# A change to a kernel

A Trainium2 kernel in raw Bass. Each change is traced through the code before it is run; then its result is given, and at the end why.

## The inputs

From the reference program:

~~~python
D_MODEL = 1024
BATCH = 1
SEQ = 512
DEPTH = 2
DEC_BATCH = 1
DEC_SEQ = 64
PAST_LEN = 256
CHUNK = 64
Q_BLOCK = 128
ROPE_THETA = 10000.0
NORM_EPS = 1e-6
NEG_INF = -1e30
A_HEADS = 8
A_D_NOPE = 64
A_D_ROPE = 32
A_D_QK = A_D_NOPE + A_D_ROPE
A_D_V = 64
A_D_CQ = 256
A_D_C = 128
A_COLS = A_D_CQ + A_D_C + A_D_ROPE
B_HEADS = 8
B_HD = 64
B_WIDTH = B_HEADS * B_HD
B_W_LORA = 64
B_A_LORA = 64
B_G_LORA = 128
B_PROJ = 3 * B_WIDTH + B_W_LORA + B_A_LORA + B_G_LORA
B_LN_EPS = 64e-5
C_HEADS = 8
C_KV_HEADS = 2
C_HD = 64
C_IDX_HEADS = 8
C_IDX_D = 64
C_TOPK = 256
C_COLS = C_HEADS * C_HD + 2 * C_KV_HEADS * C_HD + C_IDX_HEADS * C_IDX_D + C_IDX_D + C_IDX_HEADS
D_GROUPS = 4
D_WIDTH = 512
D_SPAN = 128
D_COLS = 2 * D_WIDTH
PEER_HEADS = 8
PEER_N_KEYS = 128
PEER_N_EXPERTS = PEER_N_KEYS * PEER_N_KEYS
PEER_DK = 128
PEER_TOPK = 16
PEER_BLOCK = 128
L0_IN = A_COLS + B_PROJ
L1_IN = C_COLS + D_COLS
L0_OUT_IN = A_HEADS * A_D_V + B_WIDTH
L1_OUT_IN = C_HEADS * C_HD + D_WIDTH
~~~

The reference program's inputs, by name, type and shape:

~~~text
x_prompt: float32 [1, 512, 1024]
x_sample: float32 [1, 64, 1024]
cache_a_ckv: float32 [1, 256, 128]
cache_a_krope: float32 [1, 256, 32]
state_b_wkv: float32 [1, 8, 64, 64]
state_b_shift: float32 [1, 1792]
cache_c_k: float32 [1, 256, 2, 64]
cache_c_v: float32 [1, 256, 2, 64]
cache_c_kidx: float32 [1, 256, 64]
l0_norm_mix: float32 [1024]
l0_w_in: float32 [1024, 2208]
a_q_norm: float32 [256]
a_w_uq: float32 [256, 768]
a_kv_norm: float32 [128]
a_w_ukv: float32 [128, 1024]
a_q_gain: float32 [96]
a_k_gain: float32 [96]
b_mu: float32 [1792]
b_w0: float32 [512]
b_w2: float32 [64, 512]
b_a0: float32 [512]
b_a2: float32 [64, 512]
b_g2: float32 [128, 512]
b_kk: float32 [512]
b_ka: float32 [512]
b_rk: float32 [8, 64]
b_ln_g: float32 [512]
b_ln_b: float32 [512]
l0_w_out: float32 [1024, 1024]
l0_norm_ffn: float32 [1024]
l0_peer_wq: float32 [1024, 1024]
l0_peer_keys: float32 [8, 2, 128, 64]
l0_peer_u: float32 [16384, 1024]
l0_peer_v: float32 [16384, 1024]
l1_norm_mix: float32 [1024]
l1_w_in: float32 [1024, 2376]
c_q_gain: float32 [64]
c_k_gain: float32 [64]
c_kidx_gain: float32 [64]
d_ln_g: float32 [512]
d_ln_b: float32 [512]
d_ws: float32 [4, 128, 128]
d_bs: float32 [4, 128]
l1_w_out: float32 [1024, 1024]
l1_norm_ffn: float32 [1024]
l1_peer_wq: float32 [1024, 1024]
l1_peer_keys: float32 [8, 2, 128, 64]
l1_peer_u: float32 [16384, 1024]
l1_peer_v: float32 [16384, 1024]
~~~

## The kernel

This version passes the check below. Parts that the changes do not touch are left out, as marked.

~~~python
from contextlib import ExitStack
import numpy as np
import concourse.bass as bass
from concourse import mybir
P = 128
F32 = mybir.dt.float32
U32 = mybir.dt.uint32
ALU = mybir.AluOpType
ACT = mybir.ActivationFunctionType
AX = mybir.AxisListType
D = 1024
KD = D // P
SEQ, DEC, PAST = 512, 64, 256
NT = 5
TOK = SEQ + DEC
# ... lines 16 to 19 left out
AH, ANOPE, AROPE, AQK, AV = 8, 64, 32, 96, 64
ACQ, AC = 256, 128
ACOLS = ACQ + AC + AROPE
BH, BHD, BW = 8, 64, 512
BT = 14
BPROJ = BT * P
BLN_EPS = 64e-5
DECAY = float(np.exp(-0.5))
CHK = 64
NCH = TOK // CHK
CH_, CKV, CHD = 8, 2, 64
CCOLS = 1352
DW = 512
NK = 128
PH, PK = 8, 16
# ... lines 35 to 39 left out
class Signal:
    def __init__(self, handle):
        self.h, self.base = handle, 0
    def at(self, n):
        return self.base + n
    def end(self, n):
        self.base += n
# ... lines 47 to 49 left out
    def add(self, ins):
        ins.then_inc(self.s.h, 1)
        self.n += 1
# ... lines 53 to 56 left out
class Roots:
# ... lines 58 to 74 left out
    def end(self):
        self.asked.end(self.n), self.done.end(self.n)
class Room:
    def __init__(self, flat):
        self.flat, self.at = flat, 0
    def take(self, *shape):
        n = int(np.prod(shape))
        v = self.flat[:, self.at:self.at + n]
        self.at += n
        assert self.at <= self.flat.shape[1]
        if len(shape) == 1:
            return v
        names = "abcd"[:len(shape)]
        return v.rearrange(f"p ({' '.join(names)}) -> p {' '.join(names)}", **dict(zip(names[1:], shape[1:])))
OWN = 3 * (CCOLS + 2 * DW) + 4096 + D + 83
SIDE = OWN - 2 * NT * 512
def encoder(nc, io):
    ctx = ExitStack()
    with ctx:
        def sb(stack, name, shape, dt=F32):
            return stack.enter_context(nc.sbuf_tensor(name, shape, dt))
        names = {}
        def sig(name):
            if name not in names:
                names[name] = Signal(ctx.enter_context(nc.semaphore(name)))
            return names[name]
        pairs = [ctx.enter_context(nc.psum_tensor(f"banks{i}", [P, 1024], F32)) for i in range(4)]
        bank = [pairs[i // 2][:, 512 * (i % 2):512 * (i % 2) + 512] for i in range(8)]
        X = sb(ctx, "X", [P, NT, D])
        IDN = sb(ctx, "IDN", [P, 130])
        ident = IDN[:, 0:128]
        Roots.half = IDN[:, 128:129]
        own = sb(ctx, "own", [P, OWN])
        ring = sb(ctx, "ring", [P, RING, 2 * D])
        wide = ring[:, :, :].rearrange("p r n -> p (r n)")
        side = own[:, 0:SIDE]
        done = Room(own[:, SIDE:])
# ... lines 112 to 117 stand in the diff
        def load_x(eng):
            for t in range(4):
                eng.dma_start(X[:, t, :], io["x_prompt"][0, t * P:(t + 1) * P, :]).then_inc(loaded.h, 16)
            eng.dma_start(X[0:DEC, 4, :], io["x_sample"][0]).then_inc(loaded.h, 16)
        def norm(stack, tag, gain, src_load, XN, XT, more_loads=None, place=None):
            with ExitStack() as st:
# ... lines 124 to 126 left out
                xz, sq, xn, tr, ev = (sig(n) for n in ("x_zeroed", "squares", "normed", "transposed", "evacuated"))
                nload = [0]
                roots = Roots(sig)
                with nc.Block() as block:
                    @block.sync
                    def _(sp):
                        sp.dma_start(gB[:, 0:D], gain.partition_broadcast(P)).then_inc(loaded.h, 16)
                        nload[0] += 1
                        if src_load:
                            load_x(sp)
                            nload[0] += 5
                            sp.dma_start(CST[:, :], io["cst"]).then_inc(loaded.h, 16)
                            sp.dma_start(IDN[:, :], io["idn"]).then_inc(loaded.h, 16)
# ... lines 140 to 143 left out
                    def _(act):
                        act.wait_ge(loaded.h, loaded.at(16 * nload[0]))
                        if src_load:
                            act.wait_ge(xz.h, xz.at(1))
                        for t in range(NT):
                            act.activation(junk[:, :], X[:, t, :], ACT.Square,
                                           accum_out=ss[:, t:t + 1]).then_inc(sq.h, 1)
                            act.wait_ge(sq.h, sq.base + t + 1)
                        for t in range(NT):
                            for b in range(2):
                                act.wait_ge(tr.h, tr.at(2 * t + b + 1))
                                act.activation(XT[:, 4 * b:4 * b + 4, t * P:(t + 1) * P],
                                               bank[(2 * t + b) % 4][:, :].rearrange("p (k n) -> p k n", k=4),
                                               ACT.Copy).then_inc(ev.h, 1)
                    @block.vector
                    def _(dve):
                        if src_load:
                            dve.memset(X[DEC:P, 4, :], 0.0).then_inc(xz.h, 1)
                        dve.wait_ge(loaded.h, loaded.at(16 * nload[0]))
                        asked = []
                        def mean(t):
                            dve.wait_ge(sq.h, sq.at(t + 1))
# ... lines 166 to 194 left out
        def attention(tag, rows, QT, key_of, V_of, SEL, scale, OUT, prefetch=None):
            with ExitStack() as st:
# ... lines 197 to 208 left out
                with nc.Block() as block:
# ... lines 210 to 251 left out
                    def _(dve):
# ... lines 253 to 262 left out
                        def finish(u):
                            h, j = units[u]
                            dve.wait_ge(ex.h, ex.at(u + 1))
                            dve.reciprocal(rden[:, u % 2, :], den[:, u % 3, :]).then_inc(rd.h, 1)
# ... lines 267 to 279 left out
                    def _(act):
# ... lines 281 to 289 left out
                        def copy(u):
# ... lines 291 to 295 left out
                            act.activation(ET[:, u % 2, 0:n], bank[3 + u % 2][:, 0:n], ACT.Copy).then_inc(pt.h, 1)
# ... lines 297 to 301 left out
                for s in every:
                    s.end(N)
        SH = sb(lo, "SH", [P, 3, BT])
        l0 = ExitStack()
        PA = sb(l0, "PA", [P, NT, ACOLS])
        PB = sb(l0, "PB", [P, BT, 2 + TOK])
        w_loaded = [sig(f"weights_loaded{i}") for i in range(4)]
        with ExitStack() as st:
            XT = sb(st, "XT", [P, KD, PADT])
            by, big = Room(side), Room(wide)
            W = [(by if i == 3 else big).take(KD, n) for i, n in enumerate((ACOLS, 640, 640, BPROJ - 1280))]
# ... lines 313 to 318 stand in the diff
            mm_, ev = sig("products"), sig("evacuated")
            border = sig("borders")
            with nc.Block() as block:
                @block.sync
                def _(sp):
                    sp.dma_start(SH[:, 0, :], io["shift_t"]).then_inc(border.h, 16)
                    sp.wait_ge(border.h, border.at(48))
                    sp.dma_start(io["out_b_shift_p"], SH[:, 1, :]).then_inc(stored.h, 16)
                    sp.dma_start(io["out_b_shift_s"], SH[:, 2, :]).then_inc(stored.h, 16)
                    sp.wait_ge(stored.h, stored.at(32))
# ... lines 329 to 353 left out
                def _(act):
                    n = 0
                    for t in range(NT):
                        act.wait_ge(mm_.h, mm_.at(n + 1))
                        act.activation(PA[:, t, :], bank[n % 4][:, 0:ACOLS], ACT.Copy).then_inc(ev.h, 1)
                        n += 1
                    for f in range(BT):
                        for a, b, o in ((0, SEQ, 1), (SEQ, TOK, 2)):
                            act.wait_ge(mm_.h, mm_.at(n + 1))
                            act.activation(PB[:, f, a + o:b + o], bank[n % 4][:, 0:b - a], ACT.Copy).then_inc(ev.h, 1)
                            n += 1
                @block.vector
                def _(dve):
                    dve.memset(PB[:, :, 0:1], 0.0)
                    dve.wait_ge(border.h, border.at(16))
                    dve.tensor_copy(PB[:, :, 1 + SEQ], SH[:, 0, :])
                    dve.wait_ge(ev.h, ev.at(NT + 2 * BT))
                    dve.tensor_copy(SH[:, 1, :], PB[:, :, SEQ]).then_inc(border.h, 16)
                    dve.tensor_copy(SH[:, 2, :], PB[:, :, TOK + 1]).then_inc(border.h, 16)
            for s in w_loaded:
# ... lines 374 to 380 stand in the diff
def mla(nc, io, sb, sig, bank, ident, wide, side, PA, OC, attention):
    st = ExitStack()
    big, by = Room(wide), Room(side)
    QT, KT = big.take(AH, PADT), big.take(AH, KT7 * P)
    V, MSK = by.take(KT7, AH, AV), by.take(NT, 512)
    loaded, stored, dve_chain = sig("loaded"), sig("stored"), sig("dve_chain")
    with ExitStack() as s2:
        gq, gc, gains = by.take(ACQ), by.take(AC), by.take(2, AQK)
        wuq, wukv, CQT = big.take(2, AH * AQK), big.take(AH * (ANOPE + AV)), big.take(2, PADT)
        LT = sb(s2, "LT", [P, KT7 * P])
        KRC = sb(s2, "KRC", [P, 2, AROPE])
        RT = sb(s2, "RT", [P, KT7, 32])
        CN = sb(s2, "CN", [P, NT, ACQ + AC])
        ss = sb(s2, "ssA", [P, 2, NT])
        junk = sb(s2, "junkA", [P, ACQ])
# ... lines 396 to 400 left out
        sq, cn, tr, ev = sig("squares"), sig("normed"), sig("transposed"), sig("evacuated")
# ... lines 402 to 408 left out
        with nc.Block() as block:
            @block.sync
            def _(sp):
# ... lines 412 to 416 left out
                ):
                    sp.dma_start(dst, src).then_inc(gl.h, 16)
# ... lines 419 to 424 left out
                ):
                    sp.dma_start(dst, src).then_inc(loaded.h, 16)
                sp.dma_start(MSK[:, :, :], io["mask"]).then_inc(ml.h, 16)
                sp.wait_ge(cn.h, cn.at(2 * NT))
                for t in range(4):
                    sp.dma_start(io["out_a_ckv_p"][0, t * P:(t + 1) * P, :], CN[:, t, ACQ:]).then_inc(stored.h, 16)
                    sp.dma_start(io["out_a_krope_p"][0, t * P:(t + 1) * P, :], PA[:, t, ACQ + AC:]).then_inc(stored.h, 16)
                sp.dma_start(io["out_a_ckv_s"][0], CN[0:DEC, 4, ACQ:]).then_inc(stored.h, 16)
                sp.dma_start(io["out_a_krope_s"][0], PA[0:DEC, 4, ACQ + AC:]).then_inc(stored.h, 16)
                sp.wait_ge(ml.h, ml.at(16))
                sp.wait_ge(stored.h, stored.at(160))
            @block.scalar
            def _(act):
                for t in range(NT):
                    act.activation(junk[:, :], PA[:, t, 0:ACQ], ACT.Square, accum_out=ss[:, 0, t:t + 1]).then_inc(sq.h, 1)
                    act.wait_ge(sq.h, sq.base + 2 * t + 1)
                    act.activation(junk[:, 0:AC], PA[:, t, ACQ:ACQ + AC], ACT.Square,
                                   accum_out=ss[:, 1, t:t + 1]).then_inc(sq.h, 1)
                    act.wait_ge(sq.h, sq.base + 2 * t + 2)
                for t in range(NT):
                    act.wait_ge(tr.h, tr.at(t + 1))
                    b = bank[t % 2]
                    act.activation(CQT[:, :, t * P:(t + 1) * P], b[:, 0:256].rearrange("p (k n) -> p k n", k=2),
                                   ACT.Copy).then_inc(ev.h, 1)
                    kt = t if t < 4 else 6
                    act.activation(LT[:, kt * P:(kt + 1) * P], b[:, 256:384], ACT.Copy).then_inc(ev.h, 1)
                def take(u):
                    kind, t, kt = units[u]
                    act.wait_ge(up.h, up.at(u + 1))
                    if u >= 3:
                        act.wait_ge(t2.h, t2.at(u - 2))
                    for b in range(2):
                        src = bank[2 * (u % 2) + b]
                        y = Y[:, u % 3, 4 * b:4 * b + 4, :]
                        if kind == "q":
                            ins = act.activation(y, src[:, 0:384].rearrange("p (h n) -> p h n", h=4), ACT.Copy)
                        else:
                            s4 = src[:, :].rearrange("p (h n) -> p h n", h=4)
                            act.activation(y[:, :, 0:ANOPE], s4[:, :, 0:ANOPE], ACT.Copy)
                            ins = act.activation(V[:, t, 4 * b:4 * b + 4, :], s4[:, :, ANOPE:], ACT.Copy)
                    ins.then_inc(cp.h, 1)
                def give(u):
                    kind, t, kt = units[u]
                    act.wait_ge(t2.h, t2.at(u + 1))
                    dst = QT if kind == "q" else KT
                    for b in range(2):
                        act.activation(dst[0:AQK, 4 * b:4 * b + 4, t * P:(t + 1) * P],
                                       bank[4 + 2 * (u % 2) + b][0:AQK, :].rearrange("p (h n) -> p h n", h=4),
                                       ACT.Copy).then_inc(e2.h, 1)
                act.wait_ge(loaded.h, loaded.at(16 * NL))
# ... lines 475 to 481 left out
            def _(dve):
                ch = Chain(dve, dve_chain)
                dve.wait_ge(gl.h, gl.at(64))
                dve.wait_ge(sq.h, sq.at(2 * NT))
# ... lines 486 to 492 left out
                def squares(u):
                    kind, t, kt = units[u]
# ... lines 495 to 504 left out
                dve.wait_ge(loaded.h, loaded.at(16 * NL))
# ... lines 506 to 522 left out
            def _(pe):
# ... lines 524 to 530 left out
                def lift(u):
                    kind, t, kt = units[u]
                    if u >= 2:
                        pe.wait_ge(cp.h, cp.at(u - 1))
                    for b in range(2):
                        dst = bank[2 * (u % 2) + b]
# ... lines 537 to 545 left out
                pe.wait_ge(loaded.h, loaded.at(16 * NL))
# ... lines 547 to 564 left out
def square_heads(dve, ch, y, sq, hs):
    ch(dve.tensor_tensor(sq, y, y, ALU.mult))
    ch(dve.tensor_reduce(hs, sq, AX.X, ALU.add))
def mean_heads(dve, hs, width):
    return dve.tensor_scalar(hs, hs, 1.0 / width, EPS, ALU.mult, ALU.add)
def rotate(dve, ch, y, cs, rc, rs, heads, half, done):
# ... lines 571 to 573 left out
    for a in range(2):
        ch.add(dve.tensor_tensor(rc[:, :, a, :], y4[:, :, a, :], cos.broadcast_to([P, heads, half]), ALU.mult))
        (ch if a else ch.add)(dve.tensor_tensor(rs[:, :, a, :], y4[:, :, 1 - a, :],
                                                sin.broadcast_to([P, heads, half]), ALU.mult))
    ch.add(dve.tensor_tensor(y4[:, :, 0, :], rc[:, :, 0, :], rs[:, :, 0, :], ALU.subtract))
    ins = dve.tensor_tensor(y4[:, :, 1, :], rc[:, :, 1, :], rs[:, :, 1, :], ALU.add)
    if done is None:
        ch(ins)
# ... lines 582 to 588 stand in the diff
    stackI = CST[:, 768:832]
    scanm = CST[:, 832:1408]
    loaded, stored, dve_chain = sig("loaded"), sig("stored"), sig("dve_chain")
    st = ExitStack()
    big, by = Room(wide), Room(side)
    AR, KB, VC = big.take(NCH, 4, 2, P), big.take(NCH, 4, P), big.take(NCH, 4, 64)
    BB = by.take(NCH, 4, P)
    AF = PA[:, :, :].rearrange("p t n -> p (t n)")
# ... lines 597 to 625 stand in the diff
                pool.memset(AR[:, :, :, :, :], 0.0).then_inc(zc.h, 1)
                pool.memset(BB[:, :, :, :], 0.0).then_inc(zc.h, 1)
                pool.memset(KB[:, :, :, :], 0.0).then_inc(zc.h, 1)
                pool.memset(VB[:, :, :], 0.0).then_inc(zc.h, 1)
# ... lines 630 to 706 stand in the diff
                    if p >= 2:
                        act.wait_ge(d5.h, d5.at(2 * (p - 1)))
                    for i, (dst, col) in enumerate(((T0, V_W0), (T3, V_A0))):
                        act.activation(dst[:, 0:512], bank[2 * i][:, :], ACT.Sigmoid, bias=BV[:, col + p:col + p + 1])
                        act.activation(dst[:, 512:], bank[2 * i + 1][:, 0:64], ACT.Sigmoid,
# ... lines 712 to 727 stand in the diff
                    act.activation(VC[:, 8, p, :], bank[7][:, 0:64], ACT.Copy).then_inc(vcp.h, 1)
            @block.tensor
            def _(pe):
                def lora(p):
                    w = slice(p * P, (p + 1) * P)
                    if p >= 1:
                        pe.wait_ge(zg.h, zg.at(3 * p))
                    for i, (lhs, rhs) in enumerate(((W2A[:, 0, w], LW), (W2A[:, 1, w], LW), (G2[:, w], LG))):
# ... lines 736 to 751 stand in the diff
                    pe.wait_ge(vb.h, vb.at(2 * p + 2))
                    pe.wait_ge(d5.h, d5.at(2 * p + 2))
                    for c in range(NCH):
# ... lines 755 to 765 stand in the diff
        cut = lambda buf, n, first=0: [buf[:, first + 512 * i:first + 512 * i + 512] for i in range(n)]
        doubles = lambda buf, first: buf[:, first:first + 1024].rearrange("p (q a n) -> p q a n", q=4, a=2)
        more = cut(MORE, 13) + cut(side, 5, by.at) + cut(CST, 1, 832)
        lanes = [(XF, 2560, cut(XF, 1, 4608) + more[0:9]),
                 (PF, 0, cut(PF, 10, 2048)),
                 (AF, 0, more[9:])]
        class Work:
            def __init__(self, lane):
                buf, first, slabs = lanes[lane]
                self.M1 = doubles(buf, first)
                self.M2 = doubles(buf, first + 1024)
# ... lines 777 to 792 left out
        st_sig, y_sig = sig("state_stored"), sig("y_blocks")
# ... lines 794 to 807 left out
        def pe_stage(pe, c, k):
# ... lines 809 to 831 left out
            elif k == 6:
                four(pe, b[0], w.D4, w.D4T)
                for p in range(4):
                    m = pe.transpose(b[1][:, p * P:(p + 1) * P], KB[:, c, p, :], ident)
            elif k == 7:
                m = four(pe, b[0], w.D8T, w.W2)
            elif k == 8:
                for p in range(4):
                    m = pe.transpose(b[1][:, p * P:(p + 1) * P], w.W1[:, p, :], ident)
            elif k == 9:
                m = four(pe, b[0], w.O, w.WT)
            elif k == 10:
                m = four(pe, b[1], w.NT, w.W1)
            elif k in (11, 12):
                m = four(pe, b[(k + 1) % 2], w.NT, w.W2)
            elif k == 13:
# ... lines 848 to 854 stand in the diff
                    m = pe.matmul(o, w.M2[:, p, 0, :], VC[:, c, p, :], start=False, stop=True)
            elif k == 14:
                m = four(pe, b[1], w.W2, TMP, 64)
            elif k == 15:
                for p in range(4):
                    o = b[1][:, p * 64:(p + 1) * 64]
# ... lines 861 to 863 left out
                    pe.matmul(o, AR[:, c, p, 1, :], ST[:, p, :], start=True, stop=False)
# ... lines 865 to 883 left out
        def dve_stage(dve, ch, c, k):
# ... lines 885 to 923 left out
            elif k == 15:
                ch(tt(ST[:, :, :], v64(b[1]), ST[:, :, :], ALU.add))
                tt(ST[:, :, :], ST[:, :, :], PC[:, c, :].unsqueeze(2).broadcast_to([P, 4, 64]),
                   ALU.mult).then_inc(st_sig.h, 1)
                ch(dve.tensor_reduce(ys[:, 0, :], v64(b[0]), AX.X, ALU.add))
                ch(dve.tensor_scalar(ys[:, 0, :], ys[:, 0, :], 1.0 / BHD, None, ALU.mult))
                tt(w.YC, v64(b[0]), ys[:, 0, :].unsqueeze(2).broadcast_to([P, 4, 64]),
                   ALU.subtract).then_inc(taken[lane].h, 2)
# ... lines 932 to 936 left out
            else:
                for p in range(4):
                    ins = dve.tensor_scalar(w.YQ[:, p, :], b[1][:, p * 64:(p + 1) * 64], BV[:, V_LG + p:V_LG + p + 1],
                                            BV[:, V_LB + p:V_LB + p + 1], ALU.mult, ALU.add)
# ... lines 941 to 944 left out
                o = OBT[:, :, c * 64:c * 64 + 64]
                ch(tt(o, o, w.YQ, ALU.add))
                ch(tt(o, o, G[:, :, c * 64:c * 64 + 64], ALU.mult))
                return
            ins.then_inc(taken[lane].h, parts)
        zs = sig("state_zeroed")
        wl = [sig(f"weights_loaded{i}") for i in range(2)]
        first_out = Room(wide).take(KD, D)
# ... lines 953 to 959 stand in the diff
                           made[(last - 1) % LANES].at(count(last - 1, 15) + 1))
                sp.wait_ge(stored.h, stored.at(16))
                sp.dma_start(ST[:, :, :], io["wkv_t"]).then_inc(loaded.h, 16)
                wv = io["l0_w_out"].rearrange("(k p) n -> p k n", p=P)
                for i in (1, 0):
                    k = slice(4 * i, 4 * i + 4)
                    sp.dma_start(first_out[:, k, :], wv[:, k, :]).then_inc(wl[i].h, 16)
                sp.wait_ge(st_sig.h, st_sig.at(NCH))
                sp.dma_start(io["out_b_wkv_s"], ST[:, :, :]).then_inc(stored.h, 16)
                sp.wait_ge(stored.h, stored.at(32))
            @block.tensor
            def _(pe):
                pe.wait_ge(zs.h, zs.at(2))
# ... lines 973 to 979 left out
            def _(pool):
                for c in range(NCH):
                    roots.give(pool, c, ys[:, 1, :])
            @block.vector
            def _(dve):
                ch = Chain(dve, dve_chain)
                dve.memset(ST[:, :, :], 0.0).then_inc(zs.h, 1)
# ... lines 987 to 996 stand in the diff
        for lane in range(LANES):
# ... lines 998 to 1004 stand in the diff
GROUPS = [(j, h) for j, (layer, t) in enumerate(PASSES) for h in range(4 if t == 4 else PH)]
NG = len(GROUPS)
S_ALL = NG * SLOTS
ENDS = [SLOTS * (1 + max(g for g in range(NG) if GROUPS[g][0] == j)) for j in range(len(PASSES))]
def of_slot(s):
    return PASSES[GROUPS[s // SLOTS][0]]
# ... lines 1011 to 1022 left out
class Experts:
    def __init__(self, io, sig, bank, ident, X, XN, QP, KB, ring, take):
        self.io, self.bank, self.ident = io, bank, ident
        self.X, self.XN, self.QP, self.KB, self.ring = X, XN, QP, KB, ring
# ... lines 1027 to 1031 left out
        self.OH, self.SEL, self.EF = take([2, PK, PK]), take([2, PK]), take([PK])
# ... lines 1033 to 1040 left out
        self.v_tensor, self.v_vector, self.summed = sig("v_on_tensor"), sig("v_on_vector"), sig("sums_added")
# ... lines 1042 to 1056 left out
    def act_copy(self, act, g):
# ... lines 1058 to 1060 left out
        act.activation(self.SC.rearrange("p a n -> p (a n)"), self.bank[0][:, 0:2 * NK],
                       ACT.Copy).then_inc(self.copied.h, 1)
    def act_exp(self, act, g):
        act.wait_ge(self.best.h, g + 1)
        act.activation(self.GX, self.BS, ACT.Exp, bias=self.NM, accum_out=self.GS[:, 0:1]).then_inc(self.exped.h, 1)
    def dve_route(self, dve, ch, g):
        SC, SW, TS, TI, TF, CA, CW, BS, BP, BQ, BF, OH, SEL, GS = (
# ... lines 1068 to 1169 left out
    def dve_sum(self, dve, j):
# ... lines 1171 to 1175 left out
        for half in range(2):
            q = slice(512 * half, 512 * half + 512)
            dve.tensor_tensor(self.X[0:n, t, q], self.bank[1 + half][0:n, :], self.X[0:n, t, q],
                              ALU.add).then_inc(self.summed.h, 1)
    def act_pair(self, act, s):
# ... lines 1181 to 1187 left out
        for i in range(2):
            act.activation(self.WG[:, par, k + i:k + i + 1], self.HG[:, par, k + i:k + i + 1], ACT.Copy,
                           scale=self.GT[:, g % 3, k + i:k + i + 1]).then_inc(self.weights.h, 1)
        on, cols = (self.FOLD, DEC) if of_slot(s)[1] == 4 else (self.ident, P)
        for i in range(2):
# ... lines 1193 to 1198 left out
            act.activation(self.DG[:, n % 4, 0:cols], on, ACT.Copy,
                           scale=self.WG[:, par, k + i:k + i + 1]).then_inc(self.diagonals.h, 1)
    def pe_weigh(self, pe, s):
# ... lines 1202 to 1206 left out
        first, final = (next(i for i in order if not on_vector(i)) for order in (tile, reversed(tile)))
# ... lines 1208 to 1242 left out
class Layer1:
    def __init__(self, io, sig, banks, ident, X, XN, QP, experts, own, keep, tiles, base, plan, before):
        self.io, self.banks, self.ident, self.X, self.XN, self.QP, self.ex = io, banks, ident, X, XN, QP, experts
        self.tiles, self.before, self.nt = tiles, before, len(tiles)
# ... lines 1247 to 1252 left out
        at = [0]
# ... lines 1254 to 1259 left out
        self.PC = cut(own, nt * CCOLS, [nt, CCOLS])
# ... lines 1261 to 1264 left out
        at[0] = 3 * (CCOLS + 2 * DW)
# ... lines 1266 to 1286 left out
        self.S, self.E = pair(xn, 0), pair(xn, 2 * big)
# ... lines 1288 to 1393 left out
        self.end = self.todo["act"][-1][0]
# ... lines 1395 to 1397 left out
        self.at = {}
# ... lines 1399 to 1414 left out
    def slab(self, pe, s):
        sl = (self.sl0, self.sl1)[s % 2]
# ... lines 1417 to 1420 left out
        io, nt, b = self.io, self.nt, self.banks
# ... lines 1422 to 1477 left out
    def pe(self, pe, kind, *key):
        b, ident, nt = self.banks, self.ident, self.nt
# ... lines 1480 to 1566 left out
    def act(self, act, kind, *key):
# ... lines 1568 to 1577 left out
        elif kind == "xt":
            w, i, half = key
            src = b.get(act, self.at["turn", w, i, half]).rearrange("p (k n) -> p k n", k=4)
            if w == 0:
                dst = self.QP[:, self.tiles[i], 4 * half:4 * half + 4, :]
            else:
                act.wait_ge(self.st.h, self.st.at(self.stores()))
                dst = self.XQ[:, 4 * half:4 * half + 4, i * P:(i + 1) * P]
# ... lines 1586 to 1596 left out
        elif kind == "heads":
# ... lines 1598 to 1607 left out
            else:
                kt, ikt, c = (self.KT, self.IKT, t) if t < 4 else (self.KTs, self.IKTs, 2)
# ... lines 1610 to 1833 left out
class Layer0:
    def __init__(self, io, sig, banks, ident, X, XN, QP, experts, side, late, OC, OBT, plan):
        self.io, self.banks, self.ident, self.X, self.XN, self.QP, self.ex = io, banks, ident, X, XN, QP, experts
        self.OC, self.OBT, self.before = OC, OBT, None
# ... lines 1838 to 1849 left out
        self.sq, self.mn, self.rt, self.xn, self.sl0, self.sl1, self.hs_, self.xd, self.qz = (span(n) for n in counts)
# ... lines 1851 to 1884 left out
        self.at = {}
# ... lines 1886 to 1895 left out
    def slab(self, pe, s):
        sl = (self.sl0, self.sl1)[s % 2]
# ... lines 1898 to 1914 left out
    def pe(self, pe, kind, *key):
        b, ident = self.banks, self.ident
# ... lines 1917 to 2015 left out
def tail(nc, io, sb, sig, bank, ident, half, X, own, ring, OC, OBT):
    st = ExitStack()
    XN = sb(st, "XN", [P, NT, D])
    QP = sb(st, "QP", [P, NT, PH, P])
    KB = sb(st, "KY", [P, PH + 1, 2 * NK])
    keep = sb(st, "keep", [P, 2048 + 512 + 4 + NT * 64 + 3 * CHD])
# ... lines 2022 to 2025 left out
    xl, tr, ot, mm_, ad, sq, mn, rt, xn, xt, qm, ev = (sig(n) for n in (
# ... lines 2027 to 2029 left out
    stored, xz = sig("outputs_stored"), sig("x_zeroed")
    k0 = keep[:, :]
    KT = k0[:, 0:1024].rearrange("p (a n) -> p a n", a=2)
    IKT = k0[:, 1024:1536]
# ... lines 2034 to 2039 left out
    def take(shape, dt=F32):
        named[0] += 1
        v = sb(st, f"route{named[0]}", [P] + shape, dt)
        return v[tuple(slice(None) for _ in range(len(shape) + 1))]
# ... lines 2044 to 2299 left out
    ins = {k: a[k] for k in _AS_THEY_ARE}
# ... lines 2301 to 2314 left out
    arrays, io = {}, {}
# ... lines 2316 to 2318 left out
        io[name] = nc.dram_tensor(f"in_{name}", v.shape, mybir.dt.from_np(v.dtype), kind="ExternalInput").ap()
# ... lines 2320 to 2324 left out
    for name, _ in _OUTS:
# ... lines 2326 to 2332 left out
~~~

## The check

Each version is built for the chip and then run in the instruction-level simulator with its race detector on. The run must end, and the outputs must be finite and agree with the reference within bounds. A version can fail by a data race, a semaphore race, a deadlock, NaN or inf, wrong values, a read of memory that it has not written, or a refusal by the build. The simulator fills memory that was never written with NaN and refuses most reads of bytes that still belong to an earlier tile. The race detector takes semaphore waits and drains, with what follows from them, as order. Queue order serves between TensorE's matmuls and transposes, except in the row-tile case below; on another engine it does not order a compute instruction's write after an earlier compute instruction's read, whatever the distance. It also counts as data races, when nothing orders them, two engines on one PSUM bank and 32-partition quadrant, reads included; two matmuls from different row tiles of one tiling mode into one bank and quadrant; and two Pool instructions in which different Q7 cores both read or both write the same 16 partitions, the cores being counted from each operand's start partition. A wait on an engine's compute instruction covers its earlier compute instructions. Most reads of SBUF or PSUM bytes last written under another tensor's name are refused, padding included.

## Change 1, to the kernel above

~~~diff
--- before.py
+++ after.py
@@ -112,6 +112,8 @@
         OC, OBT = done.take(NT, 512), done.take(4, PADT)
         lo = ExitStack()
         CST = sb(lo, "CST", [P, 1408])
+        BV = sb(lo, "BV", [P, V_MU + BT])
+        bv = sig("vectors_loaded")
         dve_chain = sig("dve_chain")
         loaded = sig("loaded")
         stored = sig("stored")
@@ -313,6 +315,7 @@
             wv = io["l0_w_in"].rearrange("(k p) n -> p k n", p=P)
             CW = [(0, ACOLS), (ACOLS, ACOLS + 640), (ACOLS + 640, ACOLS + 1280), (ACOLS + 1280, ACOLS + BPROJ)]
             def load_w(sp):
+                sp.dma_start(BV[:, :], io["bvec"]).then_inc(bv.h, 16)
                 for i, (a, b) in enumerate(CW):
                     sp.dma_start(W[i], wv[:, :, a:b]).then_inc(w_loaded[i].h, 16)
             norm(st, "a", io["l0_norm_mix"], True, X, XT, load_w, place=by.take)
@@ -374,7 +377,7 @@
                 s.end(16)
             mm_.end(NT + 2 * BT), ev.end(NT + 2 * BT), border.end(48), stored.end(32)
         mla(nc, io, sb, sig, bank, ident, wide, side, PA, OC, attention)
-        rwkv(nc, io, sb, sig, bank, CST, IDN, wide, side, PA, PB, OBT, X)
+        rwkv(nc, io, sb, sig, bank, CST, BV, IDN, wide, side, PA, PB, OBT, X)
         l0.close()
         lo.close()
         tail(nc, io, sb, sig, bank, ident, IDN[:, 128:129], X, own, ring, OC, OBT)
@@ -582,7 +585,7 @@
     else:
         ins.then_inc(done.h, 1)
 V_W0, V_A0, V_KK, V_KA, V_RK, V_LG, V_LB, V_MU = 0, 4, 8, 12, 16, 20, 24, 28
-def rwkv(nc, io, sb, sig, bank, CST, IDN, wide, side, PA, PB, OBT, X):
+def rwkv(nc, io, sb, sig, bank, CST, BV, IDN, wide, side, PA, PB, OBT, X):
     ident, eps = IDN[:, 0:128], IDN[:, 129:130]
     onesbd, maskSI, mask16, maskO, mask16L = (
         CST[:, 0:128], CST[:, 128:384], CST[:, 384:512], CST[:, 512:640], CST[:, 640:768])
@@ -597,29 +600,43 @@
     PC = sb(st, "PCe", [P, NCH, 4])
     XV = X[:, :, :].rearrange("p t d -> p (t d)").rearrange("p (s n) -> p s n", s=8)
     G = XV[:, 0:4, :]
+    PF = PB[:, :, :].rearrange("p f n -> p (f n)")
     with ExitStack() as s2:
         XS = sb(s2, "XS", [P, 8, TOK])
         here, more = Room(side[:, by.at:]), Room(AF)
         W2A, VB = here.take(2, BW), here.take(NCH, P)
-        BV, oka = here.take(V_MU + BT), here.take(4)
+        oka, omu, SEL = here.take(4), here.take(BT), here.take(40)
         G2 = sb(s2, "G2", [P, BW])
         T3N = sb(s2, "T3N", [P, TOK])
-        T4, T5, T0N = (more.take(TOK) for _ in range(3))
+        T4 = more.take(NCH, CHK + 1)
+        T5, T0N = more.take(TOK), more.take(TOK)
         T1, T2 = XV[:, 4, 0:TOK], XV[:, 5, 0:TOK]
-        T0S, T3S = (XV[:, 6, 0:TOK], T0N[:, :]), (XV[:, 7, 0:TOK], T3N[:, :])
-        LW, LG = XS[:, 6, :], XS[:, 7, :]
-        sh, tn, za, zg, zc, d1, e1, d2, sp1, d4, sp2, d5, vb, vm, vcp = (sig(n) for n in (
-            "shifted", "lora_in", "lora_out", "gates_taken", "zeroed", "summed", "exps", "kk_squared", "kk_sums",
-            "bonus_in", "bonus_sums", "bonus_done", "v_blocks", "v_turned", "v_copied"))
-        rt = sig("kk_norms")
+        T0S, T3S = (XV[:, 6, 0:TOK], T0N), (XV[:, 7, 0:TOK], T3N[:, :])
+        KN, RIN = PB[:, 12, 0:TOK], PB[0:8, 13, 0:TOK]
+        SELT = PB[0:8, 4, 0:512]
+        LW, LG = OBT[:, 2, 0:TOK], OBT[:, 3, 0:TOK]
+        chunks = lambda x: x.rearrange("p (c n) -> p c n", c=NCH)
+        KF, RF, VF = 4, 0, 8
+        slots = {12: LW, 13: LG}
+        slots |= {KF + p: XS[:, p, :] for p in range(4)}
+        slots |= {RF + p: XS[:, 4 + p % 2, :] for p in range(4)}
+        slots |= {VF + p: XS[:, 6 + p % 2, :] for p in range(4)}
+        mixed = [12, 13, 4, 5, 6, 7] + [f + p for p in range(4) for f in (RF, VF)]
+        bv = sig("vectors_loaded")
+        om, fs, sh, ks, tn, za, zg, zc = (sig(n) for n in (
+            "mix_ready", "scaled", "shifted", "k_shifted", "lora_in", "lora_out", "gates_taken", "zeroed"))
+        sl, stt, stc, d2, sp1, rt, ri, bc, kt = (sig(n) for n in (
+            "heads_marked", "marks_turned", "marks_copied", "kk_squared", "kk_sums", "kk_norms", "norms_inverted",
+            "norms_spread", "kk_taken"))
+        d1, e1, d4, sp2, d5, vb, vm, vcp = (sig(n) for n in (
+            "summed", "exps", "bonus_in", "bonus_sums", "bonus_done", "v_blocks", "v_turned", "v_copied"))
         with nc.Block() as block:
             @block.sync
             def _(sp):
                 sp.wait_ge(zc.h, zc.at(1))
-                for dst, src in ((W2A[0:64, 0, :], io["b_w2"]), (W2A[64:P, 1, :], io["b_a2"]), (G2[:, :], io["b_g2"]),
-                                 (BV[:, :], io["bvec"])):
+                for dst, src in ((W2A[0:64, 0, :], io["b_w2"]), (W2A[64:P, 1, :], io["b_a2"]), (G2[:, :], io["b_g2"])):
                     sp.dma_start(dst, src).then_inc(loaded.h, 16)
-                sp.wait_ge(loaded.h, loaded.at(64))
+                sp.wait_ge(loaded.h, loaded.at(48))
             @block.gpsimd
             def _(pool):
                 pool.memset(W2A[:, :, :], 0.0).then_inc(zc.h, 1)
@@ -630,77 +647,78 @@
             @block.vector
             def _(dve):
                 ch = Chain(dve, dve_chain)
-                def shift(slot, ft):
-                    x = XS[:, slot, :]
-                    ch.add(dve.tensor_tensor(x[:, 0:SEQ], PB[:, ft, 0:SEQ], PB[:, ft, 1:SEQ + 1], ALU.subtract))
-                    ch(dve.tensor_tensor(x[:, SEQ:], PB[:, ft, SEQ + 1:TOK + 1], PB[:, ft, SEQ + 2:], ALU.subtract))
-                    mu = BV[:, V_MU + ft:V_MU + ft + 1]
-                    ch.add(dve.scalar_tensor_tensor(x[:, 0:SEQ], x[:, 0:SEQ], mu, PB[:, ft, 1:SEQ + 1], ALU.mult, ALU.add))
-                    ch(dve.scalar_tensor_tensor(x[:, SEQ:], x[:, SEQ:], mu, PB[:, ft, SEQ + 2:], ALU.mult, ALU.add))
-                def blocks(dst, in0, in1, scalar=None):
+                def shift(f):
+                    x = slots[f]
+                    dve.wait_ge(fs.h, fs.at(2 * mixed.index(f) + 2))
+                    mu = BV[:, V_MU + f:V_MU + f + 1]
+                    ch.add(dve.scalar_tensor_tensor(x[:, 0:SEQ], PB[:, f, 0:SEQ], mu, x[:, 0:SEQ], ALU.mult, ALU.add))
+                    return dve.scalar_tensor_tensor(x[:, SEQ:], PB[:, f, SEQ + 1:TOK + 1], mu, x[:, SEQ:], ALU.mult, ALU.add)
+                def blocks(dst, a, b, scalar=None):
                     for h in range(2):
                         q = slice(64 * h, 64 * h + 64)
                         o = dst[q, :, 64 * h:64 * h + 64]
-                        a = in0[q, :].rearrange("p (c n) -> p c n", c=NCH)
-                        b = in1[q, :].rearrange("p (c n) -> p c n", c=NCH)
                         if scalar is None:
-                            ch.add(dve.tensor_tensor(o, a, b, ALU.mult))
+                            ch.add(dve.tensor_tensor(o, a[q], b[q], ALU.mult))
                         else:
-                            ch.add(dve.scalar_tensor_tensor(o, a, scalar, b, ALU.mult, ALU.mult))
-                dve.wait_ge(loaded.h, loaded.at(64))
-                def ahead(i, p):
-                    if p < 4:
-                        shift(3 * (p % 2) + i, 4 * i + p)
-                shift(6, 12)
-                shift(7, 13)
-                dve.engine_nop().then_inc(sh.h, 1)
-                ch(dve.tensor_scalar(oka[:, :], BV[:, V_KA:V_KA + 4], -1.0, 1.0, ALU.mult, ALU.add))
-                for i in range(3):
-                    ahead(i, 0)
+                            ch.add(dve.scalar_tensor_tensor(o, a[q], scalar, b[q], ALU.mult, ALU.mult))
+                dve.wait_ge(bv.h, bv.at(16))
+                dve.tensor_scalar(omu, BV[:, V_MU:V_MU + BT], -1.0, 1.0, ALU.mult, ALU.add).then_inc(om.h, 1)
+                dve.tensor_scalar(oka, BV[:, V_KA:V_KA + 4], -1.0, 1.0, ALU.mult, ALU.add).then_inc(om.h, 1)
+                ch(dve.memset(SEL, 0.0))
+                for h in range(2):
+                    dve.tensor_copy(SEL[:, h::10], onesbd[:, 64 * h:64 * h + 1].broadcast_to([P, 4])).then_inc(sl.h, 1)
+                for f in (12, 13):
+                    shift(f).then_inc(sh.h, 1)
                 for p in range(4):
-                    R, K, V = (XS[:, 3 * (p % 2) + i, :] for i in range(3))
+                    shift(KF + p).then_inc(ks.h, 1)
+                ch.add(shift(RF))
+                ch.add(shift(VF))
+                ch.add(dve.memset(T4[:, :, 0:1], 1.0))
+                dve.wait_ge(zc.h, zc.at(5))
+                for p in range(4):
+                    R, K, V = slots[RF + p], slots[KF + p], slots[VF + p]
                     T0, T3 = T0S[p % 2], T3S[p % 2]
                     dve.wait_ge(zg.h, zg.at(3 * p + 2))
-                    ch(dve.tensor_tensor_scan(T1, scanm, T0, 0.0, ALU.mult, ALU.add))
-                    dve.tensor_tensor(T2, T1, T0, ALU.subtract).then_inc(d1.h, 1)
-                    ahead(0, p + 1)
-                    ahead(1, p + 1)
-                    dve.wait_ge(e1.h, e1.at(3 * p + 3))
-                    ch(dve.tensor_scalar(T1, K, BV[:, V_KK + p:V_KK + p + 1], None, ALU.mult))
-                    dve.tensor_tensor(T2, T1, T1, ALU.mult).then_inc(d2.h, 1)
+                    dve.wait_ge(dve_chain.h, dve_chain.at(ch.n))
+                    dve.tensor_tensor_scan(T1, scanm, T0, 0.0, ALU.mult, ALU.add).then_inc(d1.h, 1)
                     if p == 0:
-                        dve.wait_ge(zc.h, zc.at(5))
-                    blocks(AR[:, :, p, 1, :], R, T4)
-                    ch(dve.tensor_copy(PC[:, :, p], T4[:, 63:TOK:64]))
+                        dve.wait_ge(rt.h, rt.at(1))
+                        dve.reciprocal(RIN, RIN).then_inc(ri.h, 1)
                     if p >= 1:
                         dve.wait_ge(vm.h, vm.at(p))
                     for h in range(2):
                         q = slice(64 * h, 64 * h + 64)
-                        ins = dve.tensor_copy(VB[q, :, 64 * h:64 * h + 64], V[q, :].rearrange("p (c n) -> p c n", c=NCH))
-                        ins.then_inc(vb.h, 1)
-                    dve.wait_ge(rt.h, rt.at(p + 1))
-                    ch(dve.reciprocal(T2, T2))
-                    ch(dve.tensor_tensor(T1, T1, T2, ALU.mult))
-                    blocks(AR[:, :, p, 0, :], T1, T0, -1.0)
-                    ch(dve.tensor_scalar(T2, T3, BV[:, V_KA + p:V_KA + p + 1], oka[:, p:p + 1], ALU.mult, ALU.add))
+                        dve.tensor_copy(VB[q, :, 64 * h:64 * h + 64], chunks(V)[q]).then_inc(vb.h, 1)
+                    if p < 3:
+                        ch.add(shift(RF + p + 1))
+                        ch.add(shift(VF + p + 1))
+                    dve.wait_ge(kt.h, kt.at(2 * p + 1))
+                    dve.wait_ge(bc.h, bc.at(p + 1))
+                    ch.add(dve.tensor_tensor(KN[:, 0:512], KN[:, 0:512], bank[6][:, :], ALU.mult))
+                    ch(dve.tensor_tensor(KN[:, 512:], KN[:, 512:], bank[7][:, 0:64], ALU.mult))
+                    dve.wait_ge(kt.h, kt.at(2 * p + 2))
                     ch.add(dve.tensor_tensor(K, K, T2, ALU.mult))
-                    ch(dve.tensor_tensor(T3, T1, T3, ALU.mult))
-                    blocks(BB[:, :, p, :], T3, T5)
-                    blocks(KB[:, :, p, :], K, T5)
-                    dve.wait_ge(dve_chain.h, dve_chain.at(ch.n))
+                    ch(dve.tensor_tensor(T3, KN, T3, ALU.mult))
+                    dve.wait_ge(e1.h, e1.at(2 * p + 2))
+                    blocks(AR[:, :, p, 0, :], chunks(KN), T4[:, :, 0:CHK], -1.0)
+                    blocks(AR[:, :, p, 1, :], chunks(R), T4[:, :, 1:])
+                    ch.add(dve.tensor_copy(PC[:, :, p], T4[:, :, CHK]))
                     dve.scalar_tensor_tensor(T1, R, BV[:, V_RK + p:V_RK + p + 1], K, ALU.mult, ALU.mult).then_inc(d4.h, 1)
-                    ahead(2, p + 1)
+                    blocks(BB[:, :, p, :], chunks(T3), chunks(T5))
+                    blocks(KB[:, :, p, :], chunks(K), chunks(T5))
                     dve.wait_ge(sp2.h, sp2.at(p + 1))
                     dve.tensor_tensor(OBT[:, p, 0:512], bank[6][:, :], V[:, 0:512], ALU.mult).then_inc(d5.h, 1)
                     dve.tensor_tensor(OBT[:, p, 512:TOK], bank[7][:, 0:64], V[:, 512:], ALU.mult).then_inc(d5.h, 1)
                     dve.wait_ge(d5.h, d5.at(2 * p + 2))
                     dve.wait_ge(vb.h, vb.at(2 * p + 2))
+                dve.wait_ge(dve_chain.h, dve_chain.at(ch.n))
                 dve_chain.end(ch.n)
             @block.scalar
             def _(act):
-                act.wait_ge(sh.h, sh.at(1))
-                act.activation(LW[0:64, :], LW[0:64, :], ACT.Tanh).then_inc(tn.h, 1)
-                act.activation(LG, LG, ACT.Sigmoid).then_inc(tn.h, 1)
+                def first(f):
+                    x, keep = slots[f], omu[:, f:f + 1]
+                    act.activation(x[:, 0:SEQ], PB[:, f, 1:SEQ + 1], ACT.Copy, scale=keep).then_inc(fs.h, 1)
+                    act.activation(x[:, SEQ:], PB[:, f, SEQ + 2:], ACT.Copy, scale=keep).then_inc(fs.h, 1)
                 def lora_out(p):
                     T0, T3 = T0S[p % 2], T3S[p % 2]
                     act.wait_ge(za.h, za.at(p + 1))
@@ -712,16 +730,44 @@
                                        bias=BV[:, col + p:col + p + 1]).then_inc(zg.h, 1)
                     act.activation(G[:, p, 0:512], bank[4][:, :], ACT.Copy)
                     act.activation(G[:, p, 512:TOK], bank[5][:, 0:64], ACT.Copy).then_inc(zg.h, 1)
+                act.wait_ge(om.h, om.at(2))
+                for f in (12, 13, 4, 5):
+                    first(f)
+                act.wait_ge(sh.h, sh.at(2))
+                act.activation(LW[0:64, :], LW[0:64, :], ACT.Tanh).then_inc(tn.h, 1)
+                act.activation(LG, LG, ACT.Sigmoid).then_inc(tn.h, 1)
+                for f in (6, 7):
+                    first(f)
+                for p in range(4):
+                    act.wait_ge(ks.h, ks.at(p + 1))
+                    if p == 0:
+                        act.wait_ge(stt.h, stt.at(1))
+                        act.activation(SELT, bank[7][0:8, :], ACT.Copy).then_inc(stc.h, 1)
+                    if p >= 2:
+                        act.wait_ge(sp1.h, sp1.at(p - 1))
+                    act.activation((KN, T2)[p % 2], slots[KF + p], ACT.Square,
+                                   scale=BV[:, V_KK + p:V_KK + p + 1]).then_inc(d2.h, 1)
+                    if p == 1:
+                        first(RF)
+                        first(VF)
                 lora_out(0)
+                act.wait_ge(sp1.h, sp1.at(4))
+                act.activation(RIN[:, 0:512], bank[6][0:8, :], ACT.Sqrt, bias=eps[0:8])
+                act.activation(RIN[:, 512:], bank[7][0:8, 0:64], ACT.Sqrt, bias=eps[0:8]).then_inc(rt.h, 1)
                 for p in range(4):
+                    if p >= 1:
+                        act.wait_ge(d5.h, d5.at(2 * p))
+                    act.activation(KN, slots[KF + p], ACT.Copy,
+                                   scale=BV[:, V_KK + p:V_KK + p + 1]).then_inc(kt.h, 1)
+                    act.wait_ge(zg.h, zg.at(3 * p + 2))
+                    act.activation(T2, T3S[p % 2], ACT.Identity, bias=oka[:, p:p + 1],
+                                   scale=BV[:, V_KA + p:V_KA + p + 1]).then_inc(kt.h, 1)
                     act.wait_ge(d1.h, d1.at(p + 1))
-                    act.activation(T0S[p % 2], T2, ACT.Exp, scale=-DECAY).then_inc(e1.h, 1)
-                    act.activation(T4[:, :], T1, ACT.Exp, scale=-DECAY).then_inc(e1.h, 1)
-                    act.activation(T5[:, :], T1, ACT.Exp, scale=DECAY).then_inc(e1.h, 1)
-                    act.wait_ge(sp1.h, sp1.at(p + 1))
-                    act.activation(T2[:, 0:512], bank[6][:, :], ACT.Sqrt, bias=eps)
-                    act.activation(T2[:, 512:], bank[7][:, 0:64], ACT.Sqrt, bias=eps).then_inc(rt.h, 1)
+                    act.activation(T4[:, :, 1:], chunks(T1), ACT.Exp, scale=-DECAY).then_inc(e1.h, 1)
+                    act.activation(T5, T1, ACT.Exp, scale=DECAY).then_inc(e1.h, 1)
                     if p + 1 < 4:
+                        first(RF + p + 1)
+                        first(VF + p + 1)
                         lora_out(p + 1)
                     act.wait_ge(vm.h, vm.at(p + 1))
                     act.activation(VC[:, 0:8, p, :], bank[6][:, :].rearrange("p (c n) -> p c n", c=8), ACT.Copy)
@@ -736,16 +782,29 @@
                         pe.matmul(bank[2 * i][:, :], lhs, rhs[:, 0:512], start=True, stop=True)
                         m = pe.matmul(bank[2 * i + 1][:, 0:64], lhs, rhs[:, 512:], start=True, stop=True)
                     m.then_inc(za.h, 1)
+                pe.wait_ge(sl.h, sl.at(2))
+                for p in range(4):
+                    m = pe.transpose(bank[7][0:8, p * P:(p + 1) * P], SEL[:, 8 * p:8 * p + 8], ident)
+                m.then_inc(stt.h, 1)
+                pe.wait_ge(loaded.h, loaded.at(48))
                 pe.wait_ge(tn.h, tn.at(2))
                 lora(0)
+                pe.wait_ge(stc.h, stc.at(1))
+                for p in range(4):
+                    pe.wait_ge(d2.h, d2.at(p + 1))
+                    sq = (KN, T2)[p % 2]
+                    pe.matmul(bank[6][0:8, :], SEL[:, 8 * p:8 * p + 8], sq[:, 0:512], start=(p == 0), stop=(p == 3))
+                    pe.matmul(bank[7][0:8, 0:64], SEL[:, 8 * p:8 * p + 8], sq[:, 512:], start=(p == 0),
+                              stop=(p == 3)).then_inc(sp1.h, 1)
+                pe.wait_ge(ri.h, ri.at(1))
                 for p in range(4):
                     if p + 1 < 4:
                         lora(p + 1)
                     if p >= 1:
                         pe.wait_ge(vcp.h, vcp.at(p))
-                    pe.wait_ge(d2.h, d2.at(p + 1))
-                    pe.matmul(bank[6][:, :], onesbd, T2[:, 0:512], start=True, stop=True)
-                    pe.matmul(bank[7][:, 0:64], onesbd, T2[:, 512:], start=True, stop=True).then_inc(sp1.h, 1)
+                    t = SELT[:, p * P:(p + 1) * P]
+                    pe.matmul(bank[6][:, :], t, RIN[:, 0:512], start=True, stop=True)
+                    pe.matmul(bank[7][:, 0:64], t, RIN[:, 512:], start=True, stop=True).then_inc(bc.h, 1)
                     pe.wait_ge(d4.h, d4.at(p + 1))
                     pe.matmul(bank[6][:, :], onesbd, T1[:, 0:512], start=True, stop=True)
                     pe.matmul(bank[7][:, 0:64], onesbd, T1[:, 512:], start=True, stop=True).then_inc(sp2.h, 1)
@@ -755,11 +814,10 @@
                         m = pe.matmul(bank[6 + c // 8][:, (c % 8) * 64:(c % 8) * 64 + 64], VB[:, c, :], stackI,
                                       start=True, stop=True)
                     m.then_inc(vm.h, 1)
-        rt.end(4)
-        loaded.end(64), zc.end(5), sh.end(1), tn.end(2), za.end(4), zg.end(12), d1.end(4), e1.end(12), d2.end(4)
-        sp1.end(4), d4.end(4), sp2.end(4), d5.end(8), vb.end(8), vm.end(4), vcp.end(4)
+        bv.end(16), om.end(2), fs.end(28), sh.end(2), ks.end(4), tn.end(2), za.end(4), zg.end(12), zc.end(5)
+        sl.end(2), stt.end(1), stc.end(1), d2.end(4), sp1.end(4), rt.end(1), ri.end(1), bc.end(4), kt.end(8)
+        d1.end(4), e1.end(8), d4.end(4), sp2.end(4), d5.end(8), vb.end(8), vm.end(4), vcp.end(4), loaded.end(48)
     with ExitStack() as s2:
-        BV = sb(s2, "BV2", [P, V_MU + BT])
         XF = X[:, :, :].rearrange("p t d -> p (t d)")
         PF = PB[:, :, :].rearrange("p f n -> p (f n)")
         MORE = sb(s2, "chunk_more", [P, 13 * 512])
@@ -848,7 +906,7 @@
                 if c:
                     pe.wait_ge(st_sig.h, st_sig.at(c))
                 if c == last:
-                    pe.wait_ge(loaded.h, loaded.at(32))
+                    pe.wait_ge(loaded.h, loaded.at(16))
                 for p in range(4):
                     o = b[0][:, p * 64:(p + 1) * 64]
                     pe.matmul(o, AR[:, c, p, 0, :], ST[:, p, :], start=True, stop=False)
@@ -953,7 +1011,6 @@
         with nc.Block() as block:
             @block.sync
             def _(sp):
-                sp.dma_start(BV[:, :], io["bvec"]).then_inc(loaded.h, 16)
                 sp.wait_ge(st_sig.h, st_sig.at(last))
                 sp.dma_start(io["out_b_wkv_p"], ST[:, :, :]).then_inc(stored.h, 16)
                 sp.wait_ge(made[(last - 1) % LANES].h,
@@ -987,10 +1044,9 @@
                 dve.memset(OBT[:, :, TOK:PADT], 0.0)
                 dve.memset(YB, 0.0).then_inc(zs.h, 1)
                 dve.wait_ge(zs.h, zs.at(2))
-                dve.wait_ge(loaded.h, loaded.at(16))
                 for c, k in turns:
                     if (c, k) == (last, 15):
-                        dve.wait_ge(loaded.h, loaded.at(32))
+                        dve.wait_ge(loaded.h, loaded.at(16))
                     dve_stage(dve, ch, c, k)
                 dve_chain.end(ch.n)
         roots.end()
@@ -998,7 +1054,7 @@
             n = len(range(lane, NCH, LANES)) * PRODUCTS
             made[lane].end(n), taken[lane].end(2 * n)
         y_sig.end(NCH)
-        loaded.end(32), stored.end(32), zs.end(2), st_sig.end(NCH)
+        loaded.end(16), stored.end(32), zs.end(2), st_sig.end(NCH)
     st.close()
 SETS = ((0, 1, 4), (2, 3))
 PASSES = [(layer, t) for layer in range(2) for half in SETS for t in half]
~~~

### Trace

1. The diff, in order.
- Encoder: a `BV` tensor of 42 columns and `bv` are added; `load_w` loads `BV`; `BV` is passed to `rwkv`.
- Views: `oka`, `omu`, `SEL` in `side`; `T4` is `[9, 65]`. `KN`, `RIN`, `SELT` lie in `PB` rows 12, 13, 4. `LW`, `LG` lie in `OBT` rows 2, 3. R, K, V slots lie in `XS`.
- Sync: three loads, `loaded` 48.
- DVE and ACT: the token shift is split over both engines; kk norms are computed for all heads at once.
- PE: transposes of `SEL`, 8-row sums in banks 6 and 7, a spread matmul.
- Ends are rewritten; in the chunk block the `BV2` load goes and `loaded` drops from 32 to 16.

2. Space and names. `AF` holds 5*416 = 2080; 585 + 576 + 576 = 1737 fits. `side` is 12331 - 5120 = 7211; after `BB` (4608), 2603 remain; 1024 + 1152 + 4 + 14 + 40 = 2234 fits. `BV` adds 168 bytes during the earlier phases; the total there cannot be formed. About ten semaphore names are added; the total is in left-out lines.

3. Is `BV` loaded before each read? DVE runs `dve.wait_ge(bv.h, bv.at(16))`; ACT's first use follows `act.wait_ge(om.h, om.at(2))`, incremented by DVE afterwards. PE does not read it. The chunk block comes after this block, so its removed wait loses nothing. There `loaded` has only the `ST` load: waits at 16 on PE and DVE, end 16.

4. Shift arithmetic and `fs`. ACT writes `(1-mu)*PB[f,1:513]`, DVE adds `mu*PB[f,0:512]`; the tail uses 514:578 and 513:577, 64 each. The result equals the old `(prev-cur)*mu+cur`. ACT's order is 12, 13, 4, 5, then 6, 7, then 0, 8, then 1, 9, 2, 10, 3, 11. `mixed` is the same list, so `fs.at(2*index+2)` always means that row. Total 28.

5. Do the `PB` overlays destroy live rows?
- `SELT` (row 4) is written after `ks.at(1)`, which DVE's shift of row 4 increments; that shift had waited for ACT's own reads.
- `KN` (row 12) and `RIN` (row 13) are written after `sh.at(2)`.
Rows 0 to 3 and 8 to 11 are not overlaid in this block.

6. `LW`/`LG` in `OBT` against the output write `OBT[:, p, ...]`. At p=2 DVE waits `sp2.at(3)`. PE issues `lora(3)` at the start of its p=2 trip, before that sp2 matmul, and a wait on PE covers earlier instructions. So row 2 is no longer read when overwritten; row 3 follows at p=3. Tanh and Sigmoid wait `sh.at(2)`; PE waits `tn.at(2)`, and now `loaded.at(48)` itself.

7. `SEL`. `h::10` over 40 columns gives 0,10,20,30 and 1,11,21,31. Slices `8p:8p+8` place them at local columns 2p and 2p+1: p=1 has 10 and 11 as 2 and 3; p=3 has 30 and 31 as 6 and 7. So row 2p+h sums head h of pair p. The memset is chained before the copies; PE waits `sl.at(2)`. The transposes put `[8,128]` into bank 7; ACT copies it and PE waits `stc` before reusing the bank.

8. The norm sums. Squares alternate `KN`, `T2`, `KN`, `T2`; p=2 waits `sp1.at(1)`, p=3 `sp1.at(2)`, so PE has read each buffer before reuse. Starts are at p=0 only, one group in bank 6 and one in bank 7. Each adds zero to other heads' rows, so all 8 rows are finite. ACT's Sqrt waits `sp1.at(4)`, DVE's reciprocal `rt.at(1)`, PE `ri.at(1)`. PE touches neither bank meanwhile.

9. The spread. `t` is `[8,128]` and `RIN` `[8,576]`, both from partition 0; the output repeats each head's inverse over its 64 partitions. Could the 8-row and 128-row matmuls meet in a bank unordered? Entry is ordered by `ri` or `vcp.at(p)`, exit by `d4`, which DVE increments after reading banks 6 and 7. No two such writes are left to queue order.

10. Decay. The old `T0` was exp of the exclusive sum. `T4` column 0 is 1.0 and columns 1 to 64 hold the inclusive exp, so `T4[:, :, 0:CHK]` is the exclusive one, provided `scanm` resets per chunk as the old subtraction and column 63 use imply. `PC` takes column 64, formerly 63 of the chunk. ACT never writes column 0.

11. DVE trip p=0. The chain wait covers R and V shifts and the `T4` memset. K was shifted with `ks`; ACT waited for it and signals `kt`, which DVE waits. `KN` needs `kt.at(1)` and `bc.at(1)`. `K*T2` needs `kt.at(2)`, after ACT's reads of K and of T3. The two halves of `KN` are closed by `ch`, then K and T3 by the next `ch`. `T1` is rewritten after `e1.at(2)`. The removed chain wait before `d4` is not missed: K was waited there.

12. Reuse at p=1. ACT waits `d5.at(2)` before rewriting `KN` and `T2`; DVE's reads at p=0 precede that increment. `first(2)` then overwrites the XS slot 4 used at p=0, after the same wait; `first(10)` likewise slot 6. `lora_out(2)` waits `d5.at(2)` for T0/T3. `T4`, `T5` are rewritten after `d1.at(2)`, a scan behind the chain wait and `d5`. Scan p=1 rewrites `T1` after `sp2.at(1)`.

13. Cycles? At start ACT issues 12, 13, 4, 5 without needing DVE beyond `om`; DVE then gives `sh`, ACT gives 6, 7. PE gives `stt` after `sl`, `sp1` after `tn`, `stc` and `d2`. Loop p=0: ACT's KN, T2 and, after `d1`, exps precede `first(1)`, `first(9)`; DVE waits those `fs` after `d1`, and needs only `kt`, `bc`, `e1` next. PE's `lora(1)` needs `zg.at(3)`, given by `lora_out(0)`; ACT's `vm.at(1)` follows DVE's `d5`. Last trip p=3 skips shifts and lora; `d5` 8, `vb` 8 and `vm` 4 come out. No ring.

14. Ends: om 2, fs 28, ks 4, kt 8, e1 8, d1 4, bc 4, sl 2, zg 12, loaded 48 all match the increments. Each is raised by one engine, except `loaded`, waited only at its full sum.

15. Operands. ACT Copy and Square with a `[P,1]` scale, and Identity with both pointers, fit `func(scale*in+bias)`, which the Trainium skill's ScalarE page allows. Each DVE product has at most one PSUM input. Split-half blocks start both inputs in the same quadrant.

16. Weighing. No fault is found. The riskiest new access is the loan of `OBT` rows 2 and 3 as `LW`, `LG`; `dve.wait_ge(sp2.h, sp2.at(p + 1))`, behind `lora(p + 1)` on PE, closes it. Residual doubt lies in unseen space and semaphore totals. The forecast is that the version will pass.

Verdict before the run: it passes the check (chance of passing: 84 in 100).

### Result

The version passed the check. It also gave the right result on a Trainium2 chip.

## Why change 1 passed

A near version failed with a data race:

~~~text
RaceCondition: Single-core race (core 0)
READ(PB) without proper synchronization with prior op WRITE(PB) which is DVE instruction #357, but this READ is only synchronized with DVE instructions through #350.
Prior Instruction I-2448 : DVE TensorTensor wait:S[norms_spread]>=1 out=[dt.float32@PB_set+6936:[[8092, 128], [1, 512]]] in=[dt.float32@PB_set+6936:[[8092, 128], [1, 512]], dt.float32@banks3_set:[[1024, 128], [1, 512]]] op=AluOpType.mult  update:S[dve_chain]++1
[cut]
~~~

From that version to this one:

~~~diff
--- before.py
+++ after.py
@@ -696,5 +696,5 @@
                     dve.wait_ge(bc.h, bc.at(p + 1))
                     ch.add(dve.tensor_tensor(KN[:, 0:512], KN[:, 0:512], bank[6][:, :], ALU.mult))
-                    ch.add(dve.tensor_tensor(KN[:, 512:], KN[:, 512:], bank[7][:, 0:64], ALU.mult))
+                    ch(dve.tensor_tensor(KN[:, 512:], KN[:, 512:], bank[7][:, 0:64], ALU.mult))
                     dve.wait_ge(kt.h, kt.at(2 * p + 2))
                     ch.add(dve.tensor_tensor(K, K, T2, ALU.mult))
~~~

The easiest break is `KN`, now a view of `PB` row 12, which DVE multiplies in place in two halves and soon reads again in `ch(dve.tensor_tensor(T3, KN, T3, ALU.mult))`. Both instructions are on DVE, but by the check's rule only semaphore waits and drains count as order there. The Trainium skill's VectorE page likewise states that the drain between DVE operations does not make a same-engine read-after-write safe.

The passing line is `ch(dve.tensor_tensor(KN[:, 512:], KN[:, 512:], bank[7][:, 0:64], ALU.mult))`. `Chain`'s call is in left-out lines; its use elsewhere shows that `ch` adds the increment and then waits, where `ch.add` only increments. That wait covers both halves.

In the near version this was `ch.add`. The following `dve.wait_ge(kt.h, kt.at(2 * p + 2))` orders ACT's work, not the DVE product. The message names I-2448, the product on `PB_set+6936` (12 rows of 578, hence `KN`) with 512 columns and `norms_spread` at 1, so the trip p=0. The read was synchronized only through #350, the write being #357. The reader is not printed; it is likely the `T3` product, the next DVE instruction that reads those columns of `PB`.

The trace in hindsight. Step 11 decided it: "The two halves of `KN` are closed by `ch`" is the very line that the near version lacked. Step 16 ranked the `OBT` loan as riskiest and did not single out `KN`, though its closure there also holds. 

Recounted and right: 2234 of 2603 words in `side`, 1737 of 2080 in `AF`, 28 for `fs`, 8 for `kt`.

Step 2's space and semaphore totals and step 10's per-chunk reset of `scanm` rested on left-out lines, as did the waiting half of `ch` in step 11. The pass settles the totals and agrees with the reset. The chip run gave the right result as well.

To carry over. When an edit makes a VectorE instruction write a buffer in pieces that a later VectorE instruction reads, check that a wait from which the last piece's completion follows, or an explicit drain, stands between them; a wait on another engine's signal that does not follow from those writes is no substitute.
